# A change to a kernel

A Trainium2 kernel in Tile for eight cores. Each change is traced through the code before it is run; then its result is given, and at the end why.

## The inputs

From the reference program:

~~~python
D_MODEL = 1024
BATCH = 1
SEQ = 2048
DEPTH = 2
GRID_W = 64
CTX_LEN = 256
HEAD_DIM = 64
BLOCK_Q = 128
ROPE_THETA = 10000.0
EPS = 1e-6
NEG_INF = -1e30
A_HEADS = 8
A_KV_HEADS = 2
B_HEADS = 8
NA_ROWS = 8
NA_COLS = 16
C_HEADS = 4
D_HEADS = 8
D_KV_HEADS = 2
D_WINDOW = 128
MIX_EVEN = (A_HEADS + B_HEADS) * HEAD_DIM
MIX_ODD = C_HEADS * 2 * HEAD_DIM + D_HEADS * HEAD_DIM
EVEN_SPLITS = (A_HEADS * HEAD_DIM, A_KV_HEADS * HEAD_DIM, A_KV_HEADS * HEAD_DIM,
               B_HEADS * HEAD_DIM, B_HEADS * HEAD_DIM, B_HEADS * HEAD_DIM, MIX_EVEN)
ODD_SPLITS = (C_HEADS * 2 * HEAD_DIM, C_HEADS * 2 * HEAD_DIM, C_HEADS * 2 * HEAD_DIM,
              D_HEADS * HEAD_DIM, D_KV_HEADS * HEAD_DIM, D_KV_HEADS * HEAD_DIM, MIX_ODD)
IN_EVEN = sum(EVEN_SPLITS)
IN_ODD = sum(ODD_SPLITS)
N_EVEN = (DEPTH + 1) // 2
N_ODD = DEPTH // 2
SCALE = HEAD_DIM ** -0.5
kernel_name = 'hybrid_prefix_dit_block'
_drawn_inputs = setup_float32
def setup_float32(seed: int = 0) -> dict:
    key = jax.random.key(0)
    ks = jax.random.split(key, 17)
    f32 = jnp.float32
    def nrm(k, shape, s):
        return jax.random.normal(k, shape, f32) * s
    return {
        'x': nrm(ks[0], (BATCH, SEQ, D_MODEL), 1.0),
        'c': nrm(ks[1], (BATCH, D_MODEL), 1.0),
        'ctx': nrm(ks[2], (BATCH, CTX_LEN, D_MODEL), 1.0),
        'c_ctx': nrm(ks[3], (D_MODEL,), 1.0),
        'w_mod': nrm(ks[4], (DEPTH, D_MODEL, 3 * D_MODEL), 0.5 * D_MODEL ** -0.5),
        'b_mod': nrm(ks[5], (DEPTH, 3 * D_MODEL), 0.02),
        'w_in_even': nrm(ks[6], (N_EVEN, D_MODEL, IN_EVEN), D_MODEL ** -0.5),
        'w_out_even': nrm(ks[7], (N_EVEN, MIX_EVEN, D_MODEL), MIX_EVEN ** -0.5),
        'a_q_norm': 1.0 + nrm(ks[8], (N_EVEN, HEAD_DIM), 0.02),
        'a_k_norm': 1.0 + nrm(ks[9], (N_EVEN, HEAD_DIM), 0.02),
        'b_rpb': nrm(ks[10], (N_EVEN, B_HEADS, 2 * NA_ROWS - 1, 2 * NA_COLS - 1), 0.1),
        'w_in_odd': nrm(ks[11], (N_ODD, D_MODEL, IN_ODD), D_MODEL ** -0.5),
        'w_out_odd': nrm(ks[12], (N_ODD, MIX_ODD, D_MODEL), MIX_ODD ** -0.5),
        'c_lambda': nrm(ks[13], (N_ODD, 4, HEAD_DIM), 0.1),
        'c_subln': 1.0 + nrm(ks[14], (N_ODD, 2 * HEAD_DIM), 0.02),
        'd_sinks': nrm(ks[15], (N_ODD, D_HEADS), 0.5),
        'final_norm': 1.0 + nrm(ks[16], (D_MODEL,), 0.02),
    }
def setup_float32(seed=0):
    import zlib
    import numpy as np
    out = dict(_drawn_inputs(seed))
    spreads = {}
    factors = {'ctx': 3.459,
     'b_mod': 4.96,
     'a_q_norm': 8.0,
     'a_k_norm': 8.0,
     'b_rpb': 42.059,
     'c_lambda': 8.0,
     'c_subln': 37.469,
     'd_sinks': 64.0,
     'final_norm': 8.107}
    for name, (base, spread) in spreads.items():
        noise = np.random.default_rng([zlib.crc32(name.encode()), seed]).standard_normal(out[name].shape)
        drawn = base * np.exp(spread * noise) if base else spread * noise
        out[name] = jnp.asarray(drawn.astype(out[name].dtype))
    for name, factor in factors.items():
        out[name] = (out[name] * factor).astype(out[name].dtype)
    return out
def setup_inputs():
    return {k: jnp.asarray(v).astype(jnp.bfloat16) for k, v in setup_float32(0).items()}
~~~

## The kernel

This version passes the check below. Parts that the changes do not touch are left out, as marked.

~~~python
import numpy as np
import ml_dtypes
import concourse.bass as bass
from concourse import bass_isa, mybir
from concourse.kernels.custom_comms.mesh import tile_mesh_allgather_device, tile_mesh_alltoall_device
F32, BF = mybir.dt.float32, mybir.dt.bfloat16
AF = mybir.ActivationFunctionType
ALU = mybir.AluOpType
AX = mybir.AxisListType
RG = [list(range(8))]
NT = 288
EPS = 1e-6
LAM0 = 0.8 - 0.6 * float(np.exp(-0.3))
# ... lines 14 to 32 left out
def _bf(a):
    return np.ascontiguousarray(a.astype(ml_dtypes.bfloat16))
def _tables():
    p = np.arange(128)
    ident = np.eye(128)
    blk = (p[:, None] // 64 == p[None, :] // 64).astype(np.float32)
    perm = np.zeros((128, 128))
# ... lines 40 to 44 left out
    k, q = np.meshgrid(p, p, indexing="ij")
    lo = (k >= q).astype(np.float32)
    up = (k <= q).astype(np.float32)
    cst = np.concatenate([ident, blk, np.ones((128, 128)), perm, lo, up], axis=1)
    kr, kc = p // 32, p % 32
    m = np.full((128, 7, 256), -30000.0)
    var = [(1, 0), (1, 1), (1, 2), (0, 1), (0, 2), (2, 0), (2, 1)]
    for vi, (edge, b) in enumerate(var):
        for w, (c0, n) in enumerate(GRP):
            for r in range(4):
                for c in range(c0, c0 + n):
# ... lines 56 to 64 left out
                    ok = okr & (ka >= cs) & (ka < cs + 16)
                    m[ok, vi, GOFF[w] + r * n + (c - c0)] = 0.0
    inv = 10000.0 ** (-np.arange(16, dtype=np.float32) / 16)
    rope = np.zeros((8, 128, 2, NT), np.float32)
    for r in range(8):
        t = r * 256 + np.arange(256)
        row, col = (t // 64).astype(np.float32), (t % 64).astype(np.float32)
        for d in range(128):
            f = inv[d % 16]
            ang = (row if (d % 64) < 32 else col) * f
            rope[r, d, 0, :256] = np.cos(ang)
            rope[r, d, 1, :256] = np.sin(ang)
            rope[r, d, 0, 256:] = 1.0
    edge = np.ones((8, 2), np.float32)
# ... lines 79 to 81 left out
def kernel(tc, ins, outs):
# ... lines 83 to 91 left out
    V, S, G, T = nc.vector, nc.scalar, nc.gpsimd, nc.tensor
    import contextlib
    with contextlib.ExitStack() as st:
        P1 = st.enter_context(tc.sbuf_pool(name="p1", bufs=1))
        PW = st.enter_context(tc.sbuf_pool(name="pw", bufs=1))
        P2 = st.enter_context(tc.sbuf_pool(name="p2", bufs=2))
# ... lines 98 to 118 left out
        def body(safe):
            pin[0] = False
            def wload(src, c0, n, tag, after=None):
                t = PW.tile([128, 8, n], BF, name=tag + "_w", tag=tag)
# ... lines 123 to 133 left out
            cstT = P1.tile([128, cst_np.shape[1] - 128], BF, name="cstT")
# ... lines 135 to 142 left out
            xc = PW.tile([128, 3, 1024], BF, name="xc", tag="x4")
# ... lines 144 to 149 left out
            for i, nm in enumerate(("a_q_norm", "a_k_norm")):
                nc.sync.dma_start(out=gain[i:i + 1, :].rearrange("o (a b) -> o a b", a=2), in_=dup(ins[nm][0, :]))
            zr = P1.tile([1, 560], BF, name="zr")
            G.memset(zr[:], 0.0)
# ... lines 154 to 162 left out
            G.memset(eps[:], EPS)
            scq = P1.tile([128, 1], F32, name="scq")
            G.memset(scq[0:64, :], 0.125)
            G.memset(scq[64:128, :], 1.0)
            mhalf = P1.tile([128, 8], F32, name="mhalf")
            G.memset(mhalf[:], -0.5)
            S.preload_act_table_set("natural_log_exp_and_others")
            rcs = P1.tile([128, 64], F32, name="rcs")
            G.memset(rcs[:], 1.0)
            shc = P1.tile([128, 1], F32, name="shc")
            G.memset(shc[:], -CD_SHIFT)
# ... lines 174 to 179 left out
            V.tensor_scalar(out=ce[:], in0=ce[:], scalar1=1.0, scalar2=None, op0=ALU.add)
# ... lines 181 to 184 left out
            for l in range(2):
                m_ = P1.tile([128, 8, 6], F32, name=f"mods{l}")
                mods.append(m_)
                modv.append(m_[:].rearrange("p r (j v) -> p (r j) v", j=3))
                sc1.append(P1.tile([128, 8, 2], F32, name=f"sc1{l}"))
            modms = [P1.tile([128, 3, 2], F32, name=f"modm{l}") for l in range(2)]
            def modulate(l):
# ... lines 192 to 196 left out
                V.tensor_tensor(out=modm[:], in0=mp[:, 0:6].rearrange("p (j v) -> p j v", j=3),
                                in1=cT[:, 16 + 3 * l:19 + 3 * l].unsqueeze(2).to_broadcast([128, 3, 2]), op=ALU.add)
                tile_mesh_allgather_device(tc, mods[l][:], modm[:].rearrange("p a b -> p (a b)"), "R p f -> S p R f", replica_groups=RG)
            def plus1(l):
                return V.tensor_scalar(out=sc1[l][:], in0=modv[l][:, 8:16], scalar1=1.0, scalar2=None, op0=ALU.add)
# ... lines 202 to 218 left out
            G.memset(ssx[:], 1.0)
# ... lines 220 to 230 left out
            keep = tc.keep_in_program_order
            def raw(dst, k0, n):
                for k in range(k0, k0 + n):
                    o = NT * (k - k0)
                    for t in range(2):
                        keep(T.transpose(dst[:, o + 128 * t:o + 128 * t + 128], xin[:, t, 128 * k:128 * k + 128], ident))
                    keep(T.transpose(dst[:, o + 256:o + 288], cin[:, 128 * k:128 * k + 128], ident[0:32, 0:32]))
# ... lines 238 to 242 left out
            for k in range(8):
                keep(mm(cp[:, 32 * k:32 * k + 32], cin[:, 128 * k:128 * k + 128], dgx[0:32, 2, 0:32], k == 0, True))
            keep(plus1(0))
            hc0 = P2.tile([128, 8, 32], F32, name="hc0", tag="rs")
            keep(V.tensor_tensor(out=hc0[:], in0=cp[:, 0:256].rearrange("p (k q) -> p k q", k=8), in1=sc1[0][:, :, 1:2].to_broadcast([128, 8, 32]), op=ALU.mult))
            G.tensor_tensor(out=h0[:, :, 256:NT], in0=hc0[:], in1=modv[0][:, 0:8, 1:2].to_broadcast([128, 8, 32]), op=ALU.add)
            for g in range(4):
                sp = a_tile()
                for kk in range(2):
                    k = 2 * g + kk
                    for t in range(2):
                        keep(mm(sp[:, 256 * kk + 128 * t:256 * kk + 128 * t + 128], xin[:, t, 128 * k:128 * k + 128], dgx[:, t, :], kk + t == 0, True))
                for kk in range(2):
                    k = 2 * g + kk
                    if g % 2:
                        keep(S.activation(out=h0[:, k, 0:256], in_=sp[:, 256 * kk:256 * kk + 256], func=AF.Identity, scale=sc1[0][:, k, 0:1], bias=modv[0][:, k, 0:1]))
                    else:
                        keep(V.tensor_scalar(out=h0[:, k, 0:256], in0=sp[:, 256 * kk:256 * kk + 256], scalar1=sc1[0][:, k, 0:1], scalar2=modv[0][:, k, 0:1], op0=ALU.mult, op1=ALU.add))
            def rawcopy(i):
                keep((S.copy if i else V.tensor_copy)(out=xT[:, 3 * i:3 * i + 3, :], in_=rps[i][:, 0:864].rearrange("p (k q) -> p k q", k=3)))
            rawcopy(0)
            def hmod(u, l):
                h = P1.tile([128, 8, NT], BF, name=f"h{l}", tag="h")
                for k in range(8):
                    if k % 2:
                        S.activation(out=h[:, k, 0:256], in_=u[:, k, 0:256], func=AF.Identity, scale=sc1[l][:, k, 0:1], bias=modv[l][:, k, 0:1])
                    else:
                        V.tensor_scalar(out=h[:, k, 0:256], in0=u[:, k, 0:256], scalar1=sc1[l][:, k, 0:1], scalar2=modv[l][:, k, 0:1], op0=ALU.mult, op1=ALU.add)
                hc = P2.tile([128, 8, 32], F32, name="hc", tag="rs")
                V.tensor_tensor(out=hc[:], in0=u[:, :, 256:NT], in1=sc1[l][:, :, 1:2].to_broadcast([128, 8, 32]), op=ALU.mult)
                V.tensor_tensor(out=h[:, :, 256:NT], in0=hc[:], in1=modv[l][:, 0:8, 1:2].to_broadcast([128, 8, 32]), op=ALU.add)
                return h
            def sqk(src, k):
                sq = P2.tile([128, NT], BF, name="sq", tag="sq")
# ... lines 277 to 288 left out
            def normrope(pss, g, e=G):
                R = range(len(pss))
                qg = [P2.tile([128, NT], BF, name="qg", tag="qn") for _ in R]
                sq = [P2.tile([128, NT], BF, name="sqn", tag="sq") for _ in R]
                for i in R:
                    S.activation(out=sq[i][:], in_=pss[i], func=AF.Square)
                    S.activation(out=qg[i][:], in_=pss[i], func=AF.Copy, scale=gq[:, g:g + 1])
                ss, rt = [a_tile() for _ in R], [a_tile() for _ in R]
                for i in R:
                    mm(ss[i][:, 0:NT], blk, sq[i][:], True, True)
                    mm(rt[i][:, 0:NT], perm, qg[i][:], True, True)
                rs = [P2.tile([128, NT], F32, name="rsn", tag="rs") for _ in R]
                t1 = [P2.tile([128, NT], F32, name="t1", tag="t1") for _ in R]
                t2 = [P2.tile([128, NT], F32, name="t2", tag="t2") for _ in R]
                for i in R:
# ... lines 304 to 306 left out
                for i in R:
                    S.activation(out=rs[i][:], in_=rs[i][:], func=AF.Exp, scale=-0.5)
                for i in R:
                    V.tensor_tensor(out=t2[i][:], in0=t1[i][:], in1=t2[i][:], op=ALU.add)
                return list(zip(t2, rs))
            aA = P1.tile([128, UA], BF, name="aA", tag="aA")
            G.memset(aA[:, 0:576], 0.0)
            G.memset(aA[64:65, 0:288], 1.0)
            G.memset(aA[0:1, 288:576], 1.0)
            G.memset(aA[:, 576:UA], 1.0)
            qr = P1.tile([128, 4, NT], BF, name="qr", tag="qr")
            qaug = P1.tile([128, 8, NT], BF, name="qaug", tag="qaug")
            G.memset(qaug[:], 0.0)
# ... lines 320 to 326 left out
            rps.append(jb_tile())
            raw(rps[1], 3, 3)
            rawcopy(1)
            tp = jb_tile()
            raw(tp, 6, 2)
            keep(V.tensor_copy(out=xT[:, 6:8, :], in_=tp[:, 0:576].rearrange("p (k q) -> p k q", k=2)))
# ... lines 333 to 343 left out
            w_z0 = wload(we, 2304, 1024, "x2", aA[0:1, 0:1])
# ... lines 345 to 348 left out
            tile_mesh_allgather_device(tc, rA[:], aA[:], "R p f -> S p R f", replica_groups=RG)
# ... lines 350 to 352 left out
            for j2 in range(2):
# ... lines 354 to 356 left out
                qps.append(ps)
            def qpair(j2):
# ... lines 359 to 362 left out
                G.tensor_copy(out=qaug[0:64, c:c + 2, :], in_=qr[0:64, c:c + 2, :])
                G.tensor_copy(out=qaug[64:128, 4 + c:6 + c, :], in_=qr[64:128, c:c + 2, :])
            mxn = P1.tile([128, 2, 4, 2], BF, name="mxn")
            def smax(heads, folded=()):
# ... lines 367 to 371 left out
                def fold(qt, o, i):
                    queue.append((qt, lambda: V.tensor_tensor(out=o, in0=o, in1=i, op=ALU.max)))
                def chunk(hh, qt, ch, mx, wd):
                    n = 512 if ch < 4 else 256
                    pss = [a_tile(), a_tile()]
                    for s in range(2):
# ... lines 378 to 382 left out
                        mm(pss[s][:, 0:n], qr[r, hh, 128 * qt:128 * qt + 128], kk, True, True)
                    for s in range(2):
                        if wd is None:
                            V.reduce_max(out=mx[:, s, ch:ch + 1], in_=pss[s][:, 0:n], axis=AX.X)
                        else:
                            S.copy(out=wd[:, ch, s, :], in_=pss[s][:, 0:n])
                def rows(hh):
                    rp = a_tile()
                    for qt in range(2):
                        mm(rp[64:65, 128 * qt:128 * qt + 128], mxn[:, 0, hh, qt:qt + 1], ident, qt == 0, True)
                        mm(rp[0:1, 128 * qt:128 * qt + 128], mxn[:, 1, hh, qt:qt + 1], ident, qt == 0, True)
                    V.tensor_copy(out=qaug[64:65, hh, 0:256], in_=rp[64:65, 0:256])
                    V.tensor_copy(out=qaug[0:1, 4 + hh, 0:256], in_=rp[0:1, 0:256])
                for hh in heads:
                    mxs = [P2.tile([128, 2, 5], F32, name=f"mx{t}", tag=f"mx{t}") for t in range(2)]
                    if hh in folded and wide is None:
                        wide = PW.tile([128, 2, 4, 2, 512], BF, name="wide", tag="x1")
                    for qt in range(2):
                        for ch in range(5):
                            wd = wide[:, qt] if hh in folded and ch < 4 else None
                            if wd is not None and ch == 0:
                                while any(t == qt for t, _ in queue):
                                    pop(1)
                            chunk(hh, qt, ch, mxs[qt], wd)
                            pop(2)
                            if wd is not None and ch in (1, 3):
                                fold(qt, wd[:, ch - 1], wd[:, ch])
                            if wd is not None and ch == 3:
                                w = wd[:, 0]
                                fold(qt, w, wd[:, 2])
                                for e in (256, 128):
                                    fold(qt, w[:, :, 0:e], w[:, :, e:2 * e])
                                queue.append((qt, lambda w=w, m=mxs[qt]: V.tensor_reduce(out=m[:, :, 3], in_=w[:, :, 0:128], axis=AX.X, op=ALU.max)))
# ... lines 416 to 421 left out
                        def fin(mv=mxs[qt][:, :, 3:5] if hh in folded else mxs[qt][:], o=mxn[:, :, hh, qt]):
                            V.tensor_reduce(out=o, in_=mv, axis=AX.X, op=ALU.max, negate=True)
                        queue.append((3, fin))
# ... lines 425 to 432 left out
            def both(*gens):
                gens = list(gens)
                while gens:
                    for g in list(gens):
                        try:
                            yield next(g)
                        except StopIteration:
                            gens.remove(g)
            def weave(main, side, ratio):
                due = 0.0
                for _ in main:
                    due += ratio
                    while due >= 1.0:
                        due -= 1.0
                        next(side, None)
# ... lines 448 to 451 left out
            G.memset(aB[:, :, 288:UB], 1.0)
            tB = P1.tile([128, 8, NT], BF, name="tB", tag="r1")
            n2b = P1.tile([16, 1], F32, name="n2b")
            h0w = P1.tile([128, 8, 3, 128], BF, name="h0w", tag="r4")
            rB = PW.tile([128, 8, UB], BF, name="rB", tag="x4")
# ... lines 457 to 467 left out
            def bproj2():
# ... lines 469 to 483 left out
                tile_mesh_alltoall_device(tc, rB[:], aB[:], "R p S f -> S p R f", replica_groups=RG)
# ... lines 485 to 490 left out
            def zgate(wz, h, n, z, mk=s_tile, w=512, order=(0, 2, 4, 6)):
                for m in order:
# ... lines 493 to 497 left out
                    th = P2.tile([128, 2, NT], BF, name="th", tag="th")
                    S.activation(out=th[:, :, 0:n], in_=pv, func=AF.Tanh, scale=0.5)
                    V.scalar_tensor_tensor(out=z[:, m:m + 2, 0:n], in0=th[:, :, 0:n], scalar=1.0, in1=pv, op0=ALU.add, op1=ALU.mult)
# ... lines 501 to 505 left out
            yB = P1.tile([128, 8, NT], BF, name="yB", tag="r4")
            def onorm(acc, n, on, dup, col=None):
                rc = P2.tile([128, 6], F32, name="rc", tag="rc") if col is None else rcs[:, col:col + n]
                V.reciprocal(out=rc[:, 0:n], in_=acc[:, :, 64])
                if dup:
                    V.tensor_tensor(out=on, in0=acc[:, :, 0:64].unsqueeze(2).to_broadcast([128, n, 2, 64]),
                                    in1=rc[:, 0:n].unsqueeze(2).unsqueeze(3).to_broadcast([128, n, 2, 64]), op=ALU.mult)
                else:
                    V.tensor_tensor(out=on, in0=acc[:, :, 0:64], in1=rc[:, 0:n].unsqueeze(2).to_broadcast([128, n, 64]), op=ALU.mult)
            def bprep():
                Kh[0], Qh[1] = qs[0:64], qs[64:128]
                G.tensor_copy(out=kxB[64:128], in_=rB[64:128, :, 384:416])
                G.tensor_copy(out=kxB[0:64], in_=qs[0:64, :, 384:416])
                tps = []
                for g in range(2):
                    vct = P2.tile([64, 4, 32], BF, name="vct", tag="vct")
                    G.tensor_copy(out=vct[:], in_=rB[0:64, 4 * g:4 * g + 4, 611:643])
                    tps.append(vct)
                yield
                for g in range(2):
                    tp = jb_tile()
                    tr(tp[:, 0:64], tps[g][:].rearrange("p a b -> p (a b)"), ident[0:64, 0:64])
                    V.tensor_copy(out=vcB[:, g, 0:64], in_=tp[:, 0:64])
                yield
            G.memset(vcB[:], 1.0)
# ... lines 531 to 533 left out
            class BStep:
                def __init__(self, p, j):
                    self.p, self.j = p, j
                    self.blocks = []
                    for u in range(2):
# ... lines 539 to 541 left out
                        lst = [("k", b, v0 + z) for z, b in enumerate(kb)] + [("x", 0, 0), ("x", 1, 0)]
                        self.blocks.append(lst[2 * j:2 * j + 2])
                    self.last = j == 2
                def psum(self):
# ... lines 546 to 552 left out
                    for z in range(2):
                        for w, (c0, m) in enumerate(GRP):
# ... lines 555 to 564 left out
                def stage(self, sp, sc):
                    for u in range(2):
                        n = 256 * len(self.blocks[u])
                        if n < 512:
                            G.memset(sc[:, 512 * u + n:512 * u + 512], -30000.0)
# ... lines 570 to 582 left out
                def values(self):
                    if self.j == 0:
                        bacc[self.p] = c_tile()
                    acc = bacc[self.p]
                    for z in range(2):
                        for u in range(2):
# ... lines 589 to 591 left out
                            for w in range(3):
                                o = 512 * u + 256 * z + POFF[w]
                                vv = rB[:, b, 416 + 65 * w:416 + 65 * w + 65] if t == "k" else vcB[:, b, :]
                                mm(acc[:, 195 * u + 65 * w:195 * u + 65 * w + 65], self.pt[:, o:o + 128], vv, self.j == 0 and u == 0 and z == 0 and w == 0, t == "x" and b == 1)
                    return self.last
                def normalise(self):
                    self.on = PW.tile([128, 6, 2, 64], BF, name="onB", tag=("x3a", "x3b")[self.p % 2])
                    onorm(bacc[self.p][:, 0:390].rearrange("p (w e) -> p w e", w=6), 6, self.on[:], True, 6 * self.p)
                def gate(self):
                    tp = jb_tile()
                    for w in range(6):
                        tr(tp[:, 128 * w:128 * w + 128], self.on[:, w].rearrange("p a d -> p (a d)"), ident)
                    for w, (c0, n) in enumerate(GRP):
                        for u in range(2):
                            dst = sB[:, 2 * self.p + u, 0:256].rearrange("p (r c) -> p r c", r=4)[:, :, c0:c0 + n]
                            o = 384 * u + 128 * w + VROW[w]
                            V.tensor_copy(out=dst, in_=tp[:, o:o + 4 * n].rearrange("p (r c) -> p r c", r=4))
            class BCtxStep:
# ... lines 610 to 614 left out
                def stage(self, sp, sc):
                    G.memset(sc[:, 512:1024], -30000.0)
# ... lines 617 to 622 left out
                def values(self):
                    self.acc = c_tile()
                    for g in range(2):
                        for t in range(2):
                            mm(self.acc[:, 65 * t:65 * t + 65], self.pt[:, 256 * g + 128 * t:256 * g + 128 * t + 128], vcB[:, g, :], g == 0 and t == 0, g == 1)
                    return True
                def normalise(self):
                    self.on = P2.tile([128, 2, 2, 64], BF, name="onc", tag="on")
                    onorm(self.acc[:, 0:130].rearrange("p (w e) -> p w e", w=2), 2, self.on[:], True, 24)
                def gate(self):
                    tp = jb_tile()
                    for t in range(2):
                        tr(tp[:, 128 * t:128 * t + 128], self.on[:, t].rearrange("p a d -> p (a d)"), ident)
                    V.tensor_copy(out=sB[:, :, 256:288], in_=tp[:, 0:256].rearrange("p (r q) -> p r q", r=8))
                    tile_mesh_alltoall_device(tc, yB[:], sB[:], "R p S f -> S p R f", replica_groups=RG)
            vcA = P1.tile([128, 2, 2, 65], BF, name="vcA")
            G.memset(vcA[:], 1.0)
# ... lines 640 to 642 left out
            def aprep():
                vcts = []
                for g in range(2):
                    vct = P2.tile([128, 4, 32], BF, name="vctA", tag="vctA")
                    V.tensor_copy(out=vct[:], in_=rA[:, 4 * g:4 * g + 4, 836:868])
                    vcts.append(vct)
# ... lines 649 to 652 left out
                for g in range(2):
                    tp = jb_tile()
                    tr(tp[:, 0:128], vcts[g][:].rearrange("p a b -> p (a b)"), ident)
                    V.tensor_copy(out=vcA[:, g, :, 0:64], in_=tp[:, 0:128].rearrange("p (s d) -> p s d", s=2))
# ... lines 657 to 667 left out
            class AStep:
# ... lines 669 to 677 left out
                def values(self):
                    if self.k2 == 0:
                        aacc[self.s, self.h0] = c_tile()
                    acc = aacc[self.s, self.h0]
                    for kk in range(2):
                        for i in range(4):
                            mm(acc[:, 65 * i:65 * i + 65], self.pt[:, 512 * kk + 128 * i:512 * kk + 128 * i + 128], vA(self.s, 2 * self.k2 + kk), self.k2 == 0 and kk == 0 and i == 0, self.k2 == 8 and kk == 1)
                    return self.k2 == 8
                def normalise(self):
                    acc4 = aacc[self.s, self.h0][:, 0:260].rearrange("p (i e) -> p i e", i=4)
                    on = self.on = P2.tile([128, 2, 2, 64], BF, name="onA", tag="on")
                    rc = P2.tile([128, 6], F32, name="rc", tag="rc")
# ... lines 690 to 692 left out
                def gate(self):
                    tp = jb_tile()
                    for qt in range(2):
                        tr(tp[:, 128 * qt:128 * qt + 128], self.on[:, qt].rearrange("p h d -> p (h d)"), ident)
                    m = (4 * self.s + self.h0) // 2
                    V.scalar_tensor_tensor(out=yT[:, m, 0:256], in0=tp[:, 0:256], scalar=0.5, in1=zT[:, m, 0:256], op0=ALU.mult, op1=ALU.mult)
            def acmax():
                mcx = P1.tile([128, 2], BF, name="mcx")
                for s in range(2):
# ... lines 702 to 704 left out
                    V.tensor_reduce(out=mcx[:, s:s + 1], in_=pss[:, 0:256], axis=AX.X, op=ALU.max, negate=True)
# ... lines 706 to 712 left out
            class ACtxStep:
# ... lines 714 to 720 left out
                def values(self):
                    self.acc = c_tile()
                    for s in range(2):
                        for g in range(2):
                            mm(self.acc[:, 65 * s:65 * s + 65], self.pt[:, 256 * s + 128 * g:256 * s + 128 * g + 128], vA(s, 16 + g), s == 0 and g == 0, g == 1)
                    return True
                def normalise(self):
                    self.on = P2.tile([128, 2, 2, 64], BF, name="ona", tag="on")
                    onorm(self.acc[:, 0:130].rearrange("p (w e) -> p w e", w=2), 2, self.on[:], True)
                def gate(self):
                    tp = jb_tile()
                    for s in range(2):
                        tr(tp[:, 128 * s:128 * s + 128], self.on[:, s].rearrange("p a d -> p (a d)"), ident)
                    for s in range(2):
                        for par in range(2):
                            r = slice(64 * par, 64 * par + 64)
                            tv = tp[r, 128 * s:128 * s + 128].rearrange("p (t b q) -> p t b q", t=2, b=2)[:, :, par, :]
                            V.scalar_tensor_tensor(out=yT[r, 2 * s:2 * s + 2, 256:288], in0=tv, scalar=0.5, in1=zT[r, 2 * s:2 * s + 2, 256:288], op0=ALU.mult, op1=ALU.mult)
            def pipeline(steps, due, side=(), rate=0.0, lag=2):
                N, i, c = len(steps), 0, 0.0
                while i < N + lag or any(j >= i for j in due):
                    if i < N:
                        steps[i].scores()
                    for f in due.pop(i, []):
                        f()
                    c += rate
                    while c >= 1.0:
                        c -= 1.0
                        next(side, None)
                    if lag <= i < N + lag:
                        st_ = steps[i - lag]
                        if st_.values():
                            st_.normalise()
                            due.setdefault(i + 3, []).append(st_.gate)
                            if getattr(st_, "then", None):
                                st_.then(i, due)
                    i += 1
            def exact(groups, tags):
                for steps in groups:
                    w = PW.tile([128, 2, 1024], F32, name="wide", tag=tags[0])
                    mx_ = PW.tile([128, 1024], F32, name="rowmax", tag=tags[1])
                    sc, red = w[:, 0, :], w[:, 1, :]
                    for st_ in steps:
                        st_.stage(st_.psum(), sc)
                        G.partition_all_reduce(red, sc, 128, bass_isa.ReduceOp.max)
# ... lines 766 to 777 left out
                    else:
# ... lines 779 to 782 left out
                        V.tensor_tensor(out=sv, in0=sk, in1=mv, op=ALU.subtract)
                        steps[-1].sink = P2.tile([1, 1024], BF, name="sink", tag="rs")
                        S.activation(out=steps[-1].sink[:], in_=red[0:1, :], func=AF.Exp)
                    for st_ in steps:
                        st_.stage(st_.psum(), sc)
                        V.tensor_tensor(out=sc, in0=sc, in1=mx_[:], op=ALU.subtract)
# ... lines 789 to 795 left out
            next(bp), next(bp)
            qpair(1)
            for vi, b in enumerate((0, 1, 2, 1, 2, 0, 1)):
                for w, (c0, n) in enumerate(GRP):
# ... lines 800 to 803 left out
                    tc.keep_in_program_order(G.tensor_tensor(out=o, in0=src, in1=o, op=ALU.add))
            next(bp), next(bp)
            side = chain(aprep(), smax((0, 1, 2, 3), (1, 2)), acmax())
            zg, pb = zgate(w_z0, h0, NT, zT), bprep()
            weave(chain(bp, bproj2(), (next(zg) for _ in range(5)), pb, zg), side, 1.7)
            V.tensor_reduce(out=shb[:], in_=rpl[:], axis=AX.X, op=ALU.max, negate=True)
# ... lines 810 to 816 left out
            for i, st_ in enumerate(steps):
                mix.append(st_)
                if i % 3 and bs:
                    mix.append(bs.pop(0))
# ... lines 821 to 823 left out
            exact(later, ("x1", "x2"))
            order.__exit__(None, None, None)
            dgs = P1.tile([128, 8, 128], BF, name="dgs", tag="r0")
            for m in range(8):
                G.tensor_scalar(out=dgs[:, m, :], in0=ident, scalar1=modv[1][:, 16 + m, 0:1], scalar2=None, op0=ALU.mult)
# ... lines 829 to 831 left out
            w_ckv = wload(wo, 512, 1024, "x2")
            w_dq = wload(wo, 1536, 512, "x3a", yB[0:1, 0, 0:1])
            w_cq = wload(wo, 0, 512, "x3b", yB[0:1, 0, 0:1])
            w_z1 = wload(wo, 2304, 1024, "x4", yB[0:1, 0, 0:1])
# ... lines 836 to 840 left out
            for m2 in range(4):
                for u in range(2):
# ... lines 843 to 845 left out
                    for v, (a, b) in enumerate(((0, 256), (256, NT))):
                        V.scalar_tensor_tensor(out=x1T[:, m, a:b], in0=ps[:, a:b], scalar=modv[0][:, 16 + m, v:v + 1], in1=xT[:, m, a:b], op0=ALU.mult, op1=ALU.add)
                    sq = sqk(x1T, m)
                    mm(ssn[:, 0:NT], ones, sq[:], m == 0, m == 7)
            rs1 = P2.tile([128, NT], F32, name="rs1", tag="rs")
            S.activation(out=rs1[:], in_=ssn[:, 0:NT], func=AF.Ln, scale=1.0 / 1024, bias=eps[:])
            rsb1 = P2.tile([128, NT], BF, name="rsb1", tag="rsb")
# ... lines 853 to 863 left out
            def rope1(ps, n, scl, dst):
                qn = P2.tile([128, NT], BF, name="qn", tag="qn")
# ... lines 866 to 868 left out
                t1 = P2.tile([128, NT], BF, name="t1b", tag="t1")
                V.tensor_tensor(out=t1[:, 0:n], in0=qn[:, 0:n], in1=ropeb[:, 0, 0:n], op=ALU.mult)
                t2 = P2.tile([128, NT], BF, name="t2b", tag="t2")
                V.tensor_tensor(out=t2[:, 0:n], in0=rt[:, 0:n], in1=rope[:, 1, 0:n], op=ALU.mult)
                V.tensor_tensor(out=dst, in0=t1[:, 0:n], in1=t2[:, 0:n], op=ALU.add)
            ropeb = P1.tile([128, 1, NT], BF, name="ropeb")
            G.tensor_copy(out=ropeb[:, 0, :], in_=rope[:, 0, :])
            aD = P1.tile([128, UC], BF, name="aD")
            G.memset(aD[:, 288:UC], 1.0)
            aCt = P1.tile([128, 4, UC], BF, name="aCt", tag="tabs")
            aC = [aCt[:, h] for h in range(4)]
            rD = P1.tile([128, 8, UC], BF, name="rD", tag="r4")
            rC = [P1.tile([128, 8, UC], BF, name=f"rC{h}", tag=f"r{h}") for h in range(4)]
            for h in range(4):
                G.memset(aC[h][:, 288:UC], 1.0)
# ... lines 884 to 887 left out
            for t in range(2):
# ... lines 889 to 891 left out
                pvs.append(ps[:, o:o + 512])
# ... lines 893 to 897 left out
            tile_mesh_allgather_device(tc, rD[:], aD[:], "R p f -> S p R f", replica_groups=RG)
            for t in range(2):
                S.copy(out=aCt[:, :, 288 + 129 * t:288 + 129 * t + 128], in_=pvs[t].rearrange("p (h d) -> p h d", h=4))
            for h in range(4):
# ... lines 902 to 906 left out
                tile_mesh_allgather_device(tc, rC[h][:], aC[h], "R p f -> S p R f", replica_groups=RG)
# ... lines 908 to 912 left out
            sublc = P1.tile([128, 1], F32, name="sublc")
            late(V.tensor_scalar(out=sublc[:], in0=sbl[:], scalar1=0.5 * (1.0 - LAM0), scalar2=None, op0=ALU.mult))
# ... lines 915 to 919 left out
            late(V.reduce_sum(out=ls[:], in_=lp[:], axis=AX.X))
            late(S.activation(out=ls[:], in_=ls[:], func=AF.Exp))
            lam = P1.tile([128, 1], F32, name="lam")
            late(V.scalar_tensor_tensor(out=lam[:], in0=ls[:, 0:1], scalar=LAM0, in1=ls[:, 1:2], op0=ALU.add, op1=ALU.subtract))
# ... lines 924 to 926 left out
            late(V.tensor_scalar(out=skm[:], in0=skb[:], scalar1=CD_SHIFT, scalar2=60.0, op0=ALU.subtract, op1=ALU.min))
# ... lines 928 to 930 left out
            late(V.tensor_scalar(out=skf[:], in0=skb[:], scalar1=60.0 + CD_SHIFT, scalar2=60.0 + CD_SHIFT, op0=ALU.max, op1=ALU.subtract))
# ... lines 932 to 938 left out
            for t in range(2):
                for k4 in range(2):
                    tp = jb_tile()
                    for k in range(4):
                        tr(tp[:, 128 * k:128 * k + 128], x1T[:, 4 * k4 + k, 128 * t:128 * t + 128], ident)
                    V.tensor_copy(out=x1n[:, t, 512 * k4:512 * k4 + 512], in_=tp[:, 0:512])
# ... lines 945 to 947 left out
            qd = P1.tile([128, 4, 256], BF, name="qd", tag="qr")
            qc = P1.tile([128, 4, 256], BF, name="qc")
            for j in range(4):
                ps = s_tile()
                proj2(w_dq, 64 * j, 256 + 64 * j, h1, 256, ps[:, 0:512])
                proj(lambda k: w_cq[:, k, 128 * j:128 * j + 128], lambda k: h1[:, k, 0:256], 256, ps[:, 512:768])
                rope1(ps[:, 0:256], 256, 0.125, qd[:, j, :])
                rope1(ps[:, 512:768], 256, 0.125, qc[:, j, :])
            zT1 = P1.tile([128, 8, NT], BF, name="zT1", tag="zT")
            zg = zgate(w_z1, h1, 256, zT1, a_tile, 256, (4, 6, 0, 2))
            kD = P1.tile([128, 4, 128], BF, name="kD")
            vD = P1.tile([128, 6, 130], BF, name="vD")
            prv = nc.vector.snap((pidv + 7) % 8)
            nxt = nc.vector.snap((pidv + 1) % 8)
            V.tensor_copy(out=kD[:, 0, :], in_=rD[:, bass.ds(prv, 1), 128:256].squeeze(1))
            V.tensor_copy(out=kD[:, 1:3, :], in_=aD[:, 0:256].rearrange("p (t q) -> p t q", t=2))
            V.tensor_copy(out=kD[:, 3, :], in_=rD[:, bass.ds(nxt, 1), 0:128].squeeze(1))
            V.tensor_copy(out=vD[:, 0, :], in_=rD[:, bass.ds(prv, 1), 418:548].squeeze(1))
            V.tensor_copy(out=vD[:, 1:3, :], in_=aD[:, 288:548].rearrange("p (t q) -> p t q", t=2))
            V.tensor_copy(out=vD[:, 3, :], in_=rD[:, bass.ds(nxt, 1), 288:418].squeeze(1))
            kxD = P1.tile([128, 8, 32], BF, name="kxD")
            V.tensor_copy(out=kxD[:], in_=rD[:, :, 256:288])
            G.memset(vD[:, 4:6, :], 1.0)
            for g in range(2):
                tp = jb_tile()
                vct = P2.tile([128, 4, 32], BF, name="vctD", tag="vctA")
                V.tensor_copy(out=vct[:], in_=rD[:, 4 * g:4 * g + 4, 548:580])
                tr(tp[:, 0:128], vct[:].rearrange("p a b -> p (a b)"), ident)
                V.tensor_copy(out=vD[:, 4 + g, :].rearrange("p (s e) -> p s e", s=2)[:, :, 0:64], in_=tp[:, 0:128].rearrange("p (s d) -> p s d", s=2))
            yT1 = P1.tile([128, 8, NT], BF, name="yT1", tag="yT")
            vcC = P1.tile([128, 4, 2, 129], BF, name="vcC")
            G.memset(vcC[:], 1.0)
# ... lines 980 to 987 stand in the diff
                for g in range(2):
                    tp = jb_tile()
                    vct = P2.tile([128, 4, 32], BF, name="vctC", tag="vctA")
                    V.tensor_copy(out=vct[:], in_=rC[h][:, 4 * g:4 * g + 4, 546:578])
                    tr(tp[:, 0:128], vct[:].rearrange("p a b -> p (a b)"), ident)
                    V.tensor_copy(out=vcC[:, h, g, 0:128], in_=tp[:, 0:128])
            class DStep:
                def __init__(self, b, z):
                    self.b, self.z = b, z
                def psum(self):
                    b, z = self.b, self.z
                    sp = s_tile()
                    for s in range(2):
                        r = slice(64 * s, 64 * s + 64)
                        kk = kD[r, b + z, :] if z < 3 else kxD[r, 4 * (z - 3):4 * (z - 3) + 4, :].rearrange("p a b -> p (a b)")
                        mm(sp[:, 512 * s:512 * s + 512], kk, qd[r, :, 128 * b:128 * b + 128], True, True)
                    return sp
                def mask(self):
                    if self.z == 0:
                        return mke[:, 0, :] if self.b == 0 else trilo
                    return mke[:, 1, :] if self.b == 1 else triup
                def stage(self, sp, sc):
                    V.tensor_copy(out=sc[:], in_=sp[:])
                    if self.z in (0, 2):
                        mk = P2.tile([128, 128], F32, name="mkn", tag="dg")
                        V.tensor_scalar(out=mk[:], in0=self.mask(), scalar1=1.0, scalar2=30000.0, op0=ALU.subtract, op1=ALU.mult)
                        sv = sc.rearrange("p (h q) -> p h q", h=8)
                        V.tensor_tensor(out=sv, in0=sv, in1=mk[:].unsqueeze(1).to_broadcast([128, 8, 128]), op=ALU.add)
                fold = None
                def scores(self):
                    sp = self.psum()
                    self.pt = pt = PP.tile([128, 1024], BF, name="ptd", tag="p")
# ... lines 1020 to 1035 left out
                def normalise(self):
                    on = self.on = P2.tile([128, 8, 64], BF, name="onD", tag="on")
                    for s in range(2):
# ... lines 1039 to 1041 left out
                        rc = rcs[:, c:c + 4]
# ... lines 1043 to 1045 left out
                        else:
                            V.tensor_tensor(out=rc, in0=av[:, :, 64], in1=skf[:, sl], op=ALU.mult)
                            V.tensor_tensor(out=rc, in0=rc, in1=ske[:, sl], op=ALU.add)
                            V.reciprocal(out=rc, in_=rc)
                            rf_ = P2.tile([128, 4], F32, name="rcd", tag="rcd")
# ... lines 1051 to 1053 left out
                def gate(self):
                    b = self.b
                    tp = jb_tile()
                    for m in range(4):
                        tr(tp[:, 128 * m:128 * m + 128], self.on[:, 2 * m:2 * m + 2, :].rearrange("p h d -> p (h d)"), ident)
                    V.scalar_tensor_tensor(out=yT1[:, 4:8, 128 * b:128 * b + 128], in0=tp[:, 0:512].rearrange("p (m q) -> p m q", m=4), scalar=0.5, in1=zT1[:, 4:8, 128 * b:128 * b + 128], op0=ALU.mult, op1=ALU.mult)
            class CStep:
                def __init__(self, qt, h, k0):
                    self.qt, self.h, self.k0, self.nk = qt, h, k0, min(4, 18 - k0)
                def psum(self):
                    h, qt = self.h, self.qt
                    sp = s_tile()
                    for kk in range(self.nk):
                        kt = self.k0 + kk
                        for m in range(2):
                            r = slice(64 * m, 64 * m + 64)
                            kv_ = rC[h][r, kt // 2, 128 * (kt % 2):128 * (kt % 2) + 128] if kt < 16 else kxC[r, h, 128 * (kt - 16):128 * (kt - 16) + 128]
                            mm(sp[:, 512 * m + 128 * kk:512 * m + 128 * kk + 128], kv_, qc[r, h, 128 * qt:128 * qt + 128], kk == 0, True)
                    return sp
                def stage(self, sp, sc):
                    n = 128 * self.nk
                    sv, pv = sc.rearrange("p (m e) -> p m e", m=2), sp[:].rearrange("p (m e) -> p m e", m=2)
                    if n < 512:
                        G.memset(sv[:, :, n:512], -30000.0)
                    V.tensor_copy(out=sv[:, :, 0:n], in_=pv[:, :, 0:n])
                fold = (2, 4, 128)
                def scores(self):
                    sp = self.psum()
                    self.pt = pt = PP.tile([128, 1024], BF, name="ptc", tag="p")
                    n = 128 * self.nk
                    S.activation(out=pt[:].rearrange("p (m e) -> p m e", m=2)[:, :, 0:n], in_=sp[:].rearrange("p (m e) -> p m e", m=2)[:, :, 0:n], func=AF.Exp, bias=shc[:])
                def values(self):
                    h = self.h
                    if self.k0 == 0:
                        cacc[self.qt, h] = c_tile()
                    acc = cacc[self.qt, h]
                    for kk in range(self.nk):
                        kt = self.k0 + kk
                        vv = rC[h][:, kt // 2, 288 + 129 * (kt % 2):288 + 129 * (kt % 2) + 129] if kt < 16 else vcC[:, h, kt - 16, :]
                        for m in range(2):
                            mm(acc[:, 129 * m:129 * m + 129], self.pt[:, 512 * m + 128 * kk:512 * m + 128 * kk + 128], vv, kt == 0 and m == 0, kt == 17)
# ... lines 1095 to 1119 stand in the diff
                sq2 = P2.tile([128, 2], F32, name="sq2", tag="sq2")
                junk = P2.tile([128, 512], BF, name="junk", tag="rs")
                ps = [a_tile(), a_tile()]
# ... lines 1123 to 1130 stand in the diff
                        V.tensor_scalar(out=fo[:, 1, 1024:1025], in0=ok[:, 0:1], scalar1=-1.0, scalar2=1.0, op0=ALU.mult, op1=ALU.add)
                    for n in range(2):
                        mm(ps[n][:, 0:512], yT1[:, k, 128 * t:128 * t + 128], wog[:, k, 512 * n:512 * n + 512], k == 4, k == 3)
                    if k != 3:
                        yield
                for n in range(2):
                    c = slice(512 * n, 512 * n + 512)
                    V.tensor_tensor(out=x2[:, c], in0=ps[n][:, 0:512], in1=x1n[:, t, c], op=ALU.add)
                    S.activation(out=junk[:], in_=x2[:, c], func=AF.Square, scale=1.0 / 32, accum_out=sq2[:, n:n + 1])
                for n in range(2):
                    c = slice(512 * n, 512 * n + 512)
                    (G, V)[n].tensor_tensor(out=x2f[:, n], in0=x2[:, c], in1=fnb[:, c], op=ALU.mult)
                r2 = P2.tile([128, 1], F32, name="r2", tag="r2")
                V.tensor_scalar(out=r2[:], in0=sq2[:, 0:1], scalar1=sq2[:, 1:2], scalar2=EPS, op0=ALU.add, op1=ALU.add)
# ... lines 1145 to 1155 stand in the diff
            steps += [CStep(qt, h, k0) for qt in range(2) for h in range(4) for k0 in range(0, 18, 4)]
            due = {11 + 5 * h: [lambda h=h: cprep(h)] for h in range(4)}
            fin = [finish(t) for t in range(2)]
# ... lines 1159 to 1168 stand in the diff
                    st_.then = last if st_.qt else lambda i, due: then(i, due, 0)
            if safe:
                drain(zg)
                for f in sorted(due):
                    due[f][0]()
                exact([steps[0:5], steps[5:10]], ("x3a", "x3b"))
                for t in range(2):
                    exact([steps[10 + 20 * t + 5 * h:15 + 20 * t + 5 * h] for h in range(4)], ("x3a", "x3b"))
                    drain(fin[t])
            else:
                pin[0] = True
                pipeline(steps, due, zg, 1.0)
                pin[0] = False
            for g_ in fin:
                drain(g_)
# ... lines 1184 to 1190 stand in the diff
            V.tensor_copy(out=fi[:], in_=fp[0:1, 0:1])
            return nc.values_load(fi[0:1, 0:1], min_val=0, max_val=128)
        flag = body(False)
        with tc.If(flag > 0):
            body(True)
~~~

## The check

Each version is built for the chip and then run in the instruction-level simulator with its race detector on. The run must end, and the outputs must be finite and agree with the reference within bounds. A version can fail by a data race, a semaphore race, a deadlock, NaN or inf, wrong values, a read of memory that it has not written, or a refusal by the build. The simulator fills memory that was never written with NaN and refuses most reads of bytes that still belong to an earlier tile. Tile gives a tile its slot at its first write; tiles of one tag take their slots in the order in which the code first writes them, while other ready work may be reordered; a deadlock over slots is found when the kernel is built.

## Change 1, to the kernel above

~~~diff
--- before.py
+++ after.py
@@ -980,8 +980,8 @@
             kxC = PW.tile([128, 4, 256], BF, name="kxC", tag="wc")
             fo = P1.tile([128, 2, 1026], BF, name="fo", tag="qaug")
             G.memset(fo[:, 1, 1024:1026], 0.0)
-            fr = [[PW.tile([128, 8, 1024], BF, name="fr0", tag="x2")],
-                  [PW.tile([128, 8, 512], BF, name="fr1a", tag="x4"), P1.tile([128, 8, 514], BF, name="fr1b", tag="r4")]]
+            fr0 = PW.tile([128, 8, 1024], BF, name="fr0", tag="x2")
+            fr1 = [PW.tile([128, 8, 512], BF, name="fr1a", tag="x4"), P1.tile([128, 8, 514], BF, name="fr1b", tag="r4")]
             ov = out[0].rearrange("(r t p) d -> t p r d", r=8, t=2)
             def cprep(h):
                 V.tensor_copy(out=kxC[:, h, :].rearrange("p (a b) -> p a b", a=8), in_=rC[h][:, :, 256:288])
@@ -1095,25 +1095,22 @@
                     return self.k0 == 16
                 def normalise(self):
                     acc = cacc[self.qt, self.h]
-                    rr = P2.tile([128, 1], F32, name="rr", tag="rr")
                     c = 42 + 8 * self.qt + 2 * self.h
                     V.reciprocal(out=rcs[:, c:c + 2], in_=acc[:, 0:258].rearrange("p (m e) -> p m e", m=2)[:, :, 128])
-                    V.tensor_scalar(out=rr[:], in0=rcs[:, c + 1:c + 2], scalar1=lam[:], scalar2=None, op0=ALU.mult)
                     yc = P2.tile([128, 128], F32, name="yc", tag="yc")
                     o1 = P2.tile([128, 128], F32, name="o1", tag="o1")
                     ssq = P2.tile([128, 1], F32, name="ssq", tag="ssq")
-                    V.tensor_scalar(out=o1[:], in0=acc[:, 129:257], scalar1=rr[:], scalar2=None, op0=ALU.mult)
+                    V.tensor_scalar(out=o1[:], in0=acc[:, 129:257], scalar1=rcs[:, c + 1:c + 2], scalar2=lam[:], op0=ALU.mult, op1=ALU.mult)
                     V.scalar_tensor_tensor(out=yc[:], in0=acc[:, 0:128], scalar=rcs[:, c:c + 1], in1=o1[:], op0=ALU.mult, op1=ALU.subtract)
                     V.scalar_tensor_tensor(out=o1[:], in0=yc[:], scalar=1.0 / 128, in1=yc[:], op0=ALU.mult, op1=ALU.mult, accum_out=ssq[:])
-                    V.tensor_scalar(out=ssq[:], in0=ssq[:], scalar1=EPS, scalar2=None, op0=ALU.add)
-                    G.tensor_tensor(out=ssq[:], in0=ssq[:], in1=mhalf[:, 0:1], op=ALU.pow)
+                    G.tensor_scalar(out=ssq[:], in0=ssq[:], scalar1=EPS, scalar2=-0.5, op0=ALU.add, op1=ALU.pow)
                     yn = self.yn = P2.tile([128, 128], BF, name="yn", tag="yn")
                     V.tensor_scalar(out=yn[:], in0=yc[:], scalar1=ssq[:], scalar2=None, op0=ALU.mult)
                 def gate(self):
                     h, qt = self.h, self.qt
                     tp = jb_tile()
                     tr(tp[:, 0:128], self.yn[:], ident)
-                    V.scalar_tensor_tensor(out=yT1[:, h, 128 * qt:128 * qt + 128], in0=tp[:, 0:128], scalar=sublc[:], in1=zT1[:, h, 128 * qt:128 * qt + 128], op0=ALU.mult, op1=ALU.mult)
+                    keep(V.scalar_tensor_tensor(out=yT1[:, h, 128 * qt:128 * qt + 128], in0=tp[:, 0:128], scalar=sublc[:], in1=zT1[:, h, 128 * qt:128 * qt + 128], op0=ALU.mult, op1=ALU.mult))
             def finish(t):
                 x2w = PW.tile([128, 2, 1024], F32, name="x2", tag=("x3a", "x3b")[t])
                 x2, x2f = x2w[:, 0], x2w[:, 1].rearrange("p (n e) -> p n e", n=2)
@@ -1123,8 +1120,8 @@
                 for k in (4, 5, 6, 7, 0, 1, 2, 3):
                     if k == 3 and t == 1 and not safe:
                         ok = P2.tile([128, 2], F32, name="ok", tag="ok")
-                        V.tensor_reduce(out=ok[:, 0:1], in_=rcs[:], axis=AX.X, op=ALU.min)
-                        V.tensor_reduce(out=ok[:, 1:2], in_=rcs[:], axis=AX.X, op=ALU.max)
+                        keep(V.tensor_reduce(out=ok[:, 0:1], in_=rcs[:], axis=AX.X, op=ALU.min))
+                        keep(V.tensor_reduce(out=ok[:, 1:2], in_=rcs[:], axis=AX.X, op=ALU.max))
                         V.tensor_scalar(out=ok[:, 0:1], in0=ok[:, 0:1], scalar1=RC_MIN, scalar2=None, op0=ALU.is_ge)
                         V.tensor_scalar(out=ok[:, 1:2], in0=ok[:, 1:2], scalar1=RC_MAX, scalar2=None, op0=ALU.is_le)
                         V.tensor_tensor(out=ok[:, 0:1], in0=ok[:, 0:1], in1=ok[:, 1:2], op=ALU.mult)
@@ -1145,11 +1142,17 @@
                 G.tensor_tensor(out=r2[:], in0=r2[:], in1=mhalf[:, 0:1], op=ALU.pow)
                 V.tensor_scalar(out=fo[:, t, 0:512], in0=x2f[:, 0], scalar1=r2[:], scalar2=None, op0=ALU.mult)
                 S.activation(out=fo[:, t, 512:1024], in_=x2f[:, 1], func=AF.Copy, scale=r2[:])
-                for j, f in enumerate(fr[t]):
-                    w = f.shape[2]
-                    tile_mesh_allgather_device(tc, f[:], fo[:, t, 512 * j:512 * j + w], "R p f -> S p R f", replica_groups=RG)
-                    e = min(1024, 512 * j + w)
-                    nc.sync.dma_start(out=ov[t][:, :, 512 * j:e], in_=f[:, :, 0:e - 512 * j])
+                if t == 0:
+                    tile_mesh_allgather_device(tc, fr0[:], fo[:, 0, 0:1024], "R p f -> S p R f", replica_groups=RG)
+                    nc.sync.dma_start(out=ov[0], in_=fr0[:])
+                else:
+                    with tc.collective(replica_groups=RG, shared_outs=[f[:] for f in fr1], sems=2) as cc:
+                        for j, f in enumerate(fr1):
+                            cc.remote_dma_broadcast_einops(f[:], fo[:, 1, 512 * j:512 * j + f.shape[2]], remote_sem=cc.sems[j], repeat="R p f -> S p R f")
+                        for j, f in enumerate(fr1):
+                            cc.wait_inc(cc.sems[j], 16, acquire=[f[:]])
+                    for j, f in enumerate(fr1):
+                        nc.sync.dma_start(out=ov[1][:, :, 512 * j:512 * j + 512], in_=f[:, :, 0:512])
                 yield
             dacc, cacc = {}, {}
             steps = [DStep(b, z) for b in range(2) for z in range(5)]
@@ -1159,10 +1162,11 @@
             def then(i, due, t):
                 for j in range(5):
                     due.setdefault(i + min(j + 1, 4), []).extend([lambda: next(fin[t], None)] * (1, 1, 2, 3, 1)[j])
-            for j, i in enumerate((46, 47, 48, 49, 50, 51)):
+            for i in (46, 47):
                 due.setdefault(i, []).append(lambda: next(fin[1], None))
             def last(i, due):
-                due.setdefault(i + 1, []).append(lambda: next(fin[1], None))
+                for j in (1, 1, 2, 2, 2):
+                    due.setdefault(i + j, []).append(lambda: next(fin[1], None))
                 due[i + 3].append(lambda: next(fin[1], None))
             for st_ in steps:
                 if isinstance(st_, CStep) and st_.h == 3 and st_.k0 == 16:
@@ -1184,7 +1188,7 @@
             if safe:
                 return None
             fl = P2.tile([128, 1], BF, name="fl", tag="fl")
-            V.reduce_max(out=fl[:], in_=fr[1][1][:, :, 512], axis=AX.X)
+            V.reduce_max(out=fl[:], in_=fr1[1][:, :, 512], axis=AX.X)
             fp = a_tile()
             mm(fp[0:1, 0:1], fl[:], ones[:, 0:1], True, True)
             fi = P2.tile([1, 1], mybir.dt.int32, name="fi", tag="fi")
~~~

### Trace

1. Hunks in diff order.
   - Hunk 1: nested list `fr` becomes `fr0` (PW, tag x2, [128,8,1024]) and the list `fr1` (PW x4 [128,8,512]; P1 r4 [128,8,514]).
   - Hunk 2: `CStep.normalise` drops `rr`, merges two scalar multiplies into one, and moves the EPS add and the power into one GpSimd `tensor_scalar`; the gate's write of `yT1` is wrapped in `keep`.
   - Hunk 3: the two reductions over `rcs` are wrapped in `keep`.
   - Hunk 4: for t=0 the gather is unchanged in kind; for t=1 one `tc.collective` with `sems=2` carries two broadcasts and two waits, and two output DMAs follow the block.
   - Hunk 5: the schedule of `fin[1]` pulls changes.
   - Hunk 6: the flag reads `fr1[1]` instead of `fr[1][1]`.

2. Names. Do all readers of `fr` move? The printed uses are the gather loop and `V.reduce_max(... fr[1][1][:, :, 512] ...)`; both change. Shapes, tags and pools are identical to before, so space does not grow; `rr` goes away. `mhalf` is still read by `r2`, and its memset remains.

3. `o1` arithmetic. The old form was acc · (rc · lam); the new one is `scalar1=rcs[:, c + 1:c + 2], scalar2=lam[:]`, op0 and op1 mult, so (acc · rc) · lam. That differs by fp32 rounding only. Both pointer scalars are F32 [128,1], which meets the Trainium skill's VectorE rule that two pointer scalars share a dtype. The only tensor input is PSUM `acc[:, 129:257]`. `rcs` columns c and c+1 come from the reciprocal just above, and `lam` is written before the steps begin. For qt=0,h=0, c=42; for qt=1,h=3, c=42+8+6=56, so columns 56 and 57 of 64: in range.

4. `ssq`. Is GpSimd allowed here? `G.tensor_scalar(out=ssq[:], in0=ssq[:], scalar1=EPS, scalar2=-0.5, op0=ALU.add, op1=ALU.pow)` touches only SBUF F32, and GpSimd's ban is on PSUM. The value is (ssq+EPS)^-0.5, as the two old instructions gave. `ssq` is produced by VectorE's `accum_out`, read on GpSimd, then read by VectorE for `yn`; these are tile accesses, for which Tile makes the semaphores. The input is a mean of squares plus 1e-6, so it is positive and no NaN arises. `ALU.pow` on GpSimd already appears as `G.tensor_tensor(... op=ALU.pow)`, and nothing printed forbids an immediate exponent there.

5. `keep`. Could the ordering make a cycle? The newly kept instructions are VectorE gates and two VectorE reductions. A kept instruction can be made to follow only ones traced before it, and its data inputs are traced before it too: the gate needs `tr(tp...)`, `sublc` and `zT1`; the reductions need `rcs`. All edges point backward in trace order, so the printed order itself satisfies them. Slot waits need checking with the schedule in the next step.

6. Schedule of `fin[1]`. There are 10 D steps and 40 C steps, so N=50 and lag=2. `finish` yields after seven of eight k values, then once at the end: eight pulls are needed.
   - At 46 and 47: k=4 and k=5.
   - The last step is index 49; its `values` runs at i=51, which sets `due[54]=[gate]` and then calls `last(51)`.
   - `for j in (1, 1, 2, 2, 2)`: at 52, k=6 and 7; at 53, k=0, 1 and 2.
   - `due[i + 3].append` puts the eighth pull after the gate at 54: k=3 and the tail.

   Total 2+5+1=8. Since `while i < N + lag or any(j >= i for j in due)` continues while keys remain, trips 52, 53 and 54 run.

7. Is any `yT1` column read before its gate? For t=1, k=4..7 come from DStep b=1, long before 46. Head h of qt=1 ends at step index 34+5h, has values at 36+5h and its gate at 39+5h: 39, 44, 49, 54. k=0, 1 and 2 are read at 53, after 39, 44 and 49; k=3 is read at 54 after its gate in the same list. For t=0, values of step 29 run at 31, the gate is at 34, and the eight pulls fall at 32, 33, 34 (two), and 35 (four), with k=3 last. That holds.

8. PSUM of `fin[1]`. The two `a_tile` accumulators are taken at the pull at 46 and held until 54, k==4 starting and k==3 stopping. `fin[0]` has ended by 35, and `zg`, at one pull per trip, is far earlier. No second start falls into these banks while they are open. The first pull was at 46 before as well, so the holding interval does not begin earlier.

9. `rcs` and the flag. At k==3,t=1 all normalisations, up to the one at 51, have been traced, so the reductions read final columns. `fo[:, 1, 1024:1025]` gets 1 − ok before the broadcast; column 1025 has its memset zero. `fo[:, 1, 0:1024]` is written by VectorE (0:512) and ScalarE (512:1024).

10. The t=1 collective. j=0 sends `fo[:, 1, 0:512]`, width 512 to `fr1a`; j=1 sends `fo[:, 1, 512:1026]`, width 514 to `fr1b`. All 1026 columns are written. Each broadcast has its own semaphore, `cc.sems[0]` and `cc.sems[1]`, each with one wait of 16. Could one wait be met by the other's increments? The Trainium skill warns that two DMAs in flight sharing one semaphore can satisfy a wait early; here they do not share. Is 16 the full count? Eight senders feed each semaphore, so 16 means 2 from each. The implementation of the collective and its increment per sender are not printed, so this stays unproven rather than contradicted.

11. Receive buffers and readers. Could a peer write while the old tile of tag x4 or r4 is still read? Both are declared in `shared_outs`; x4 held `w_z1`, last read by the early `zg`, and r4 held `rD`, last read in the D preparation. No deadlock over slots follows, as those readers are traced well before 54. Both waits carry `acquire=[f[:]]`, and the output DMAs follow the block: widths 512 into columns 0:512 and 512:1024, matching the old slices. `fr0` covers 0:1024 in one DMA, as before. No `yield` lies inside the `with`.

12. Flag. `fr1[1][:, :, 512]` is source column 1024 of every rank, so all cores see one maximum and take the same branch. In the safe body the column keeps its memset zero and the flag code is skipped.

13. Weighing. The arithmetic, pull counts and gate order close. The riskiest new access is the read of `fr1b` by its output DMA and the flag reduction after the merged collective; `cc.wait_inc(cc.sems[j], 16, acquire=[f[:]])` closes it, subject to the unprinted increment count. A wrong count there would be a hang or an early read, but no printed line shows one. The forecast is a pass.

Verdict before the run: it passes the check (chance of passing: 77 in 100).

### Result

The version was refused by the build.

~~~text
AssertionError: tensor_scalar on nc.gpsimd: op0=add and op1=pow must each be one of bypass, add, subtract, mult, max, min, is_equal, is_gt, is_ge, is_le, is_lt, the Pool engine's TENSOR_SCALAR op set (neuron-cc: NCC_IXCG966 "Instruction engine check failed (Pool)"; a bit-vector op pair is a Vector-engine-only form there, NCC_IBIR766). not_equal and the bit-vector ops run on nc.vector.tensor_scalar; divide, pow, mod and abs_max on neither engine's tensor_scalar
~~~

## Trying a fix

The build stops at a `tensor_scalar on nc.gpsimd` with op0=add and op1=pow: each must be in the Pool engine's TENSOR_SCALAR set, which has add and no pow. The only printed line of that form is in `CStep.normalise`: `G.tensor_scalar(out=ssq[:], in0=ssq[:], scalar1=EPS, scalar2=-0.5, op0=ALU.add, op1=ALU.pow)`, which the change put in place of a VectorE add of EPS and a GpSimd `tensor_tensor` power with `mhalf`. Step 4 took the `tensor_tensor` use of pow as licence for the scalar form; the message says that divide, pow, mod and abs_max run on neither engine's `tensor_scalar`, so moving it to VectorE is no cure. A repair can supply the power as `G.tensor_tensor` with `mhalf[:, 0:1]`, as `finish` still does for `r2`, and the EPS add before it. The add is in the permitted set, so it can stay on GpSimd, where the change moved it.

~~~diff
--- before.py
+++ after.py
@@ -1104,5 +1104,6 @@
                     V.scalar_tensor_tensor(out=yc[:], in0=acc[:, 0:128], scalar=rcs[:, c:c + 1], in1=o1[:], op0=ALU.mult, op1=ALU.subtract)
                     V.scalar_tensor_tensor(out=o1[:], in0=yc[:], scalar=1.0 / 128, in1=yc[:], op0=ALU.mult, op1=ALU.mult, accum_out=ssq[:])
-                    G.tensor_scalar(out=ssq[:], in0=ssq[:], scalar1=EPS, scalar2=-0.5, op0=ALU.add, op1=ALU.pow)
+                    G.tensor_scalar(out=ssq[:], in0=ssq[:], scalar1=EPS, scalar2=None, op0=ALU.add)
+                    G.tensor_tensor(out=ssq[:], in0=ssq[:], in1=mhalf[:, 0:1], op=ALU.pow)
                     yn = self.yn = P2.tile([128, 128], BF, name="yn", tag="yn")
                     V.tensor_scalar(out=yn[:], in0=yc[:], scalar1=ssq[:], scalar2=None, op0=ALU.mult)
~~~

The add alone is a permitted Pool form, and the power returns to the `tensor_tensor` form that the passing version built with; `ssq` keeps its dtype, size and value. Both instructions touch the same partitions of one tile, so no new space or cross-partition read appears. The remaining risk is what the refusal hid: the merged `tc.collective` with two semaphores, its announced count of 16 each, the kept order, and the eight pulls of `fin[1]`. The count fits two per sender from eight pushes. Chance of passing: 77 in 100.

The patched version passed the check.

The pass confirms that the power in two-tensor form builds and that the EPS add is accepted on GpSimd; the merged collective and the new `fin[1]` schedule passed with it, though no run tested either alone. The patched version was not run on a chip. The patch cures the fault and gives up only the single-instruction form of add and power. No other printed `tensor_scalar` uses `pow`.

## Why change 1 failed

The deciding rule comes from the build's message: legality is judged per instruction and engine, and each op of a Pool `tensor_scalar` must belong to that instruction's own set. The assertion fires while the instruction is being built, before any data or ordering matters. Before the change these lines were protected because the exponent came from the tile `mhalf` through the two-tensor form, which the build accepts.

On a chip. The build refuses this version, so no program exists and nothing reaches a chip.

The trace in hindsight. Step 4 is wrong. It quoted the exact line, checked memory space and dtype, then closed with "`ALU.pow` on GpSimd already appears as `G.tensor_tensor(... op=ALU.pow)`, and nothing printed forbids an immediate exponent there". That treated the lack of a printed rule as permission. The printed code gave a hint: both powers, for `ssq` and for `r2`, take their exponent from a memset tile, `mhalf`, although the exponent is a constant. A whole tile kept for -0.5 suggests that the scalar form was unavailable; it does not prove it, and the op set itself stands only in the message.

Step 10 left the count of 16 unproven. It is settled: in these two `repeat=` pushes each sender adds 2 to every receiver's semaphore, so eight senders give 16, and the patched version passed with that count. Step 11's claim that the output DMAs are safe holds because `acquire=[f[:]]` makes this core's later accesses wait for the count; the `wait_inc` call itself executes nothing. Step 13 looked for the risk in the collective instead of in this instruction.

To carry over. When a change writes an instruction in a new form or on another engine, fused or not, check each op against the op set of that instruction on that engine; `pow` accepted in GpSimd's `tensor_tensor` says nothing about `tensor_scalar`, which takes it on neither GpSimd nor VectorE.
